# A change to a kernel

A Trainium2 kernel in raw Bass. Each change is traced through the code before it is run; then its result is given, and at the end why.

## The inputs

From the reference program:

~~~python
D_MODEL = 1024
BATCH = 1
SEQ = 512
DEPTH = 2
GRID_W = 64
CTX_LEN = 256
N_EVEN = (DEPTH + 1) // 2
N_ODD = DEPTH // 2
NORM_EPS = 1e-6
N_MOD = 6
SSD_WIDTH = D_MODEL
SSD_HEAD_DIM = 64
SSD_HEADS = SSD_WIDTH // SSD_HEAD_DIM
SSD_STATE = 128
SSD_GROUPS = 2
SSD_CONV = 3
SSD_CHUNK = 128
SSD_XBC = SSD_WIDTH + 2 * SSD_GROUPS * SSD_STATE
DT_PROJ_SCALE = 0.1
HY_WIDTH = D_MODEL
HY_SHORT = 3
HY_BANDS = 16
HY_EMB = 1 + 2 * HY_BANDS
HY_FFN = 64
HY_FAST_DECAY = 0.3
HY_SLOW_DECAY = 1.5
HY_DECAY_TARGET = 1e-2
COL_XBC = SSD_WIDTH
COL_DT = COL_XBC + SSD_XBC
COL_HY = COL_DT + 2 * SSD_HEADS
IN_COLS = COL_HY + 3 * HY_WIDTH
MIX_WIDTH = SSD_WIDTH + HY_WIDTH
ATTN_HEAD_DIM = 64
ATTN_Q_HEADS = 16
ATTN_KV_HEADS = 4
ATTN_GROUP = ATTN_Q_HEADS // ATTN_KV_HEADS
ATTN_Q_WIDTH = ATTN_Q_HEADS * ATTN_HEAD_DIM
ATTN_KV_WIDTH = ATTN_KV_HEADS * ATTN_HEAD_DIM
QKV_COLS = ATTN_Q_WIDTH + 2 * ATTN_KV_WIDTH
ATTN_SCALE = ATTN_HEAD_DIM ** -0.5
WINDOW = 128
ATTN_BLOCK = 128
~~~

The reference program's inputs, by name, type and shape:

~~~text
x: float32 [1, 512, 1024]
c: float32 [1, 1024]
ctx: float32 [1, 256, 1024]
c_ctx: float32 [1024]
ada_w: float32 [2, 1024, 6144]
ada_b: float32 [2, 6144]
norm1_g: float32 [2, 1024]
norm2_g: float32 [2, 1024]
hy_in_w: float32 [1, 1024, 5664]
ssd_conv_w: float32 [1, 3, 1536]
ssd_conv_b: float32 [1, 1536]
ssd_dt_bias: float32 [1, 2, 16]
ssd_a_log: float32 [1, 2, 16]
ssd_d: float32 [1, 16]
ssd_norm_g: float32 [1, 1024]
hy_conv_w: float32 [1, 3, 3072]
hy_conv_b: float32 [1, 3072]
hy_w1: float32 [1, 33, 64]
hy_b1: float32 [1, 64]
hy_w2: float32 [1, 64, 64]
hy_b2: float32 [1, 64]
hy_w3: float32 [1, 64, 64]
hy_b3: float32 [1, 64]
hy_w4: float32 [1, 64, 2048]
hy_freq: float32 [1, 3, 64]
hy_bias: float32 [1, 1024]
hy_out_w: float32 [1, 2048, 1024]
attn_qkv_w: float32 [1, 1024, 1536]
attn_sinks: float32 [1, 16]
attn_out_w: float32 [1, 1024, 1024]
ffn_w_in: float32 [2, 1024, 5632]
ffn_w_out: float32 [2, 2816, 1024]
final_g: float32 [1024]
~~~

## The kernel

This version passes the check below. Parts that the changes do not touch are left out, as marked.

~~~python
import concourse.bass as bass
import numpy as np
from concourse import mybir
from contextlib import ExitStack
D = 1024
LAT, CTX = 512, 256
TOK = LAT + CTX
P = 128
KT = D // P
HEADS, HD, GROUPS, STATE = 16, 64, 2, 128
XBC_BLKS = (D + 2 * GROUPS * STATE) // P
HY_FFN, HY_BANDS = 64, 16
# ... lines 13 to 15 left out
FB = FFN // P
FH = FB // 2
# ... lines 18 to 23 left out
STEPS = 2 * TOK // P
SLOTS = 3
JT = 16
HALF = JT // 2
DOWN = (6, 5)
SEGS = ((0, LAT), (LAT, TOK))
# ... lines 30 to 36 left out
VEC_W = _at
# ... lines 38 to 51 left out
    for layer in range(2):
# ... lines 53 to 55 left out
        for half in range(2):
# ... lines 57 to 59 left out
JOBS, AT = weight_jobs()
def job_blocks(kind):
    return {"ada": 0, "out0": 1, "down": 1, "v": 0}.get(kind, 2)
def plan():
    used, turn, out, last = [0, 0, 1], 0, [], None
    for kind, layer, _ in JOBS:
# ... lines 66 to 69 left out
        for u in range(n):
            pair = u if n == 2 else turn
# ... lines 72 to 79 left out
PAIR = {g: n for n, g in enumerate([g for g, job in enumerate(JOBS) if job[0] == "ada"][::2])}
G0 = AT["out0"]
SPLIT = [g for g, job in enumerate(JOBS) if job[0] != "ada"]
NTH = {g: n for n, g in enumerate(SPLIT)}
def width(g, b):
    return DOWN[b] if JOBS[g][0] == "down" else HALF
def uses(u, g):
    return sum(p == u for blocks in PLAN[:g] for p, _ in blocks) + (u == 2)
def along(values, i):
    if isinstance(i, int):
# ... lines 90 to 93 left out
class Count:
# ... lines 95 to 104 left out
    def enter(self, i, per):
        self.i, self.per, self.base = i, per, self.n
        if not isinstance(i, int):
            self.first = True
# ... lines 109 to 112 left out
def build_kernel(nc, A, out):
# ... lines 114 to 119 left out
    with ctx:
        def sb(name, shape):
            return ctx.enter_context(nc.sbuf_tensor(name, shape, f32))
# ... lines 123 to 125 left out
        Xt = sb("residual", [P, KT * TOK])
        X = Xt[:, :].rearrange("p (k t) -> p k t", k=KT)
        hn_at = -(-nc.sbuf_base // 32) * 32
        HNt = sb("normed", [P, KT * TOK])
        w_at = -(-nc.sbuf_base // 32) * 32
        W = sb("weights", [P, SLOTS, JT, P])
# ... lines 132 to 137 stand in the diff
        r_at = -(-nc.sbuf_base // 32) * 32
        R = sb("phase", [P, 29184])
        wd_at = -(-nc.sbuf_base // 32) * 32
        WD = sb("w_dt", [P, KT, 32])
        spu_at = -(-nc.sbuf_base // 32) * 32
        SPU = sb("softplus_tmp", [P, 2, 192])
        def part(name, base, at, *dims):
            return nc.alloc_sbuf_tensor_at(name, [P, *dims], f32r, offset=base + 4 * at)
        WH = part("weights_hi", r_at, 26112, 2, HALF, P)
        WL = part("weights_lo", w_at, 0, SLOTS, JT, P)
        WDH, WDL = part("w_dt_hi", spu_at, 0, KT, 32), part("w_dt_lo", wd_at, 0, KT, 32)
        HNH0 = part("normed_first_hi", x_at, 0, KT, TOK)
        YGH = part("mixed_hi", r_at, 0, 2, KT, TOK)
        YGL = [part("ssd_lo", r_at, 18432, KT, TOK), part("hyena_lo", r_at, 12288, KT, TOK)]
        HNH = part("normed_hi", r_at, 16896, KT, TOK)
        HNL = part("normed_lo", hn_at, 0, KT, TOK)
        HIDH = part("hidden_hi", r_at, 0, FH, TOK)
        HIDL = part("hidden_lo", r_at, FH * TOK, FH, TOK)
# ... lines 156 to 158 left out
        T = Tt[:, :].rearrange("p (k t) -> p k t", k=4)
# ... lines 160 to 181 left out
        G = region(12288, KT, TOK)
# ... lines 183 to 191 left out
        SSA = Tt[:, 1024:2048].rearrange("p (a c) -> p a c", a=2)
# ... lines 193 to 226 left out
        PS = ctx.enter_context(nc.psum_tensor("psum", [P, 8, 512], f32))
        PSF = PS[:, :, :].rearrange("p b c -> p (b c)")
        def pair(u):
            return PSF[:, 1024 * u:1024 * u + TOK]
# ... lines 231 to 235 left out
        def vec(name, n, w=1):
            return V[:, _cols[name] + n:_cols[name] + n + w]
# ... lines 238 to 260 left out
        (fb_ready, mlp_mm, mlp_arg, mlp_red, mlp_sin,
# ... lines 262 to 270 left out
         n_rec, n_spread, kg_rec, kg_spread, inv_ready, sq_order, wdt_in, wdt_hi, wdt_lo, row_copied, flipped, sums_ready, n_summed, hn_hi, hid_hi, hid_ready, ssq_added, mix_hi, mix_lo, at_othi, at_otlo) = (sem(n) for n in names.split())
# ... lines 272 to 289 left out
        def job_turns(eng, name, count, body, chain=None, per=0, peel=0):
            first = AT[name]
# ... lines 292 to 307 left out
        def _(sp):
            def load(gs, i, old):
                s = gs[0] % SLOTS
                for b in range(2):
                    if old == "steps":
                        sp.wait_ge(s_y, 4 * STEPS)
# ... lines 314 to 316 left out
                    sp.dma_start(W[:, s, HALF * b:HALF * b + n, :],
                                 A["wall"][along(gs, i), :, HALF * b * P:(HALF * b + n) * P].rearrange(
                                     "p (t n) -> p t n", n=P)).then_inc(w_loaded[s][b], 16)
            def run(first, end, old):
                full = (end - first) // SLOTS
                def turn(i):
                    for r in range(SLOTS):
                        load([first + n * SLOTS + r for n in range(full)], i, old)
                loops(sp, full, turn)
                for g in range(first + full * SLOTS, end):
                    load([g], 0, old)
            cuts = {0, SLOTS, G0 + 2, G0 + SLOTS, len(JOBS)}
            for g in range(1, len(JOBS)):
                if (JOBS[g][0] == "down") != (JOBS[g - 1][0] == "down"):
                    cuts.add(g)
            cuts = sorted(cuts)
            for lo, hi in zip(cuts, cuts[1:]):
                run(lo, hi, "" if lo < SLOTS else "steps" if lo == G0 + 2 else "product")
# ... lines 335 to 338 left out
        def _(pe):
            mm = pe.matmul
            def half_ready(gs, i, b):
                if JOBS[gs[0]][0] == "ada":
                    pe.wait_ge(w_loaded[gs[0] % SLOTS][b], along([16 * (g // SLOTS + 1) for g in gs], i))
                else:
                    pe.wait_ge(w_lo, along([2 * NTH[g] + b + 1 for g in gs], i))
            def pair_ready(gs, i, b):
                u = PLAN[gs[0]][b][0]
                if PLAN[gs[0]][b][1] or len(gs) > 1:
                    pe.wait_ge(pair_free[u], along([PLAN[g][b][1] for g in gs], i))
                return u
            def tiles(gs, acc, b, n, rhs, segs, first, last, by_tile=None):
# ... lines 352 to 365 stand in the diff
                    half_ready(gs, i, b)
                    u = pair_ready(gs, i, b)
                    tiles(gs, pair(u), b, KT, rhs, segs, True, True, by_tile if b == 0 else None)
                    if b == 0 and between:
                        between()
            def one_block(gs, i, rhs, segs=SEGS, by_tile=None):
                u = pair_ready(gs, i, 0)
                n0 = width(gs[0], 0)
# ... lines 374 to 380 stand in the diff
                    s = jobs[0] % SLOTS
                    for b in range(2):
                        half_ready(jobs, i, b)
                        if part == b == 0 and not (len(gs) == 1 and PAIR[gs[0]] == 0):
                            pe.wait_ge(row_copied, along([PAIR[g] for g in gs], i))
                        for k in range(2):
                            ins = mm(PS[0:2, 6, :], CS[:, 4 * part + 2 * b + k, :],
# ... lines 388 to 390 left out
            def flips(gs, i):
                if PAIR[gs[0]] == 0:
                    pe.wait_ge(c_in, 16)
                pe.wait_ge(row_copied, along([PAIR[g] + 1 for g in gs], i))
                row = ROWS[PAIR[gs[-1]] >= 8]
                for q in range(4):
                    col = along([4 * JOBS[g][2] + 2 * q + 96 * JOBS[g][1] for g in gs], i)
# ... lines 398 to 403 stand in the diff
                    pe.wait_ge(sq_ready, k + 1)
                    for a, b in segs:
                        ins = mm(NP[:, a:b], C[:, ONES, :], T[:, k % 2, a:b], start=k == 0, stop=k == KT - 1)
                    ins.then_inc(sq_mm, 1)
            def norm_sum(n, segs=SEGS):
                tiles = segs[-1][1] // P
                pe.wait_ge(sums_ready, n + 1)
                for t in range(tiles):
                    ins = mm(NS[:, 2 * t:2 * t + 2], T[:, 3, t * P:t * P + P], C[:, ONES, 0:2],
# ... lines 413 to 415 left out
                for t in range(tiles):
                    ins = mm(NP[:, t * P:t * P + P], RS[1][:, 2 * t:2 * t + 1].broadcast_to([P, P]),
# ... lines 418 to 420 left out
            early = list(range(AT["ada_a"], AT["uv"], 2))
# ... lines 422 to 430 left out
            for layer in range(3):
                if layer:
                    pe.wait_ge(mlp_sin, layer)
                for a, b in SEGS:
                    if layer == 0:
                        ins = mm(PSF[0:64, a:b], W1S[0:HY_EMB, :], ZT[0:HY_EMB, a:b], start=True, stop=True)
                    else:
                        ins = mm(PSF[0:64, a:b], WS[0:64, layer - 1, :], HF[0:64, layer - 1, a:b],
# ... lines 439 to 443 left out
            for c in range(2):
                for t in range(6):
# ... lines 446 to 450 left out
                    for j in range(2):
                        ins = mm(PS[:, 2 * (n % 2) + j, :], HF[0:64, 2, t * P:t * P + P],
# ... lines 453 to 459 left out
                for q in range(8):
                    ins = mm(PS[:, 4, 2 * q:2 * q + 2], SSA[:, q // 4, P * (q % 4):P * (q % 4) + P],
# ... lines 462 to 464 left out
                for q in range(8):
                    ins = mm(PSF[:, 2048 + P * q:2048 + P * q + P],
                             KR[1][:, 2 * q:2 * q + 1].broadcast_to([P, P]), C[:, IDENT, :], start=True, stop=True)
                ins.then_inc(kg_spread, 1)
                for f in range(6):
# ... lines 470 to 472 left out
                    for j in range(2):
# ... lines 474 to 478 left out
                        for t in ts:
                            o = (t * 512 + f * P) if lat else (2048 + (t - 4) * 256 + (f - 4) * P)
                            ins = mm(PS[:, n % 4, :], tab[:, o:o + P], SD[:, j, t, :],
# ... lines 482 to 490 left out
            def transposes_u(i, first=False):
                pe.wait_ge(u_ready, i + 1)
                if not first:
                    pe.wait_ge(tp_copied, i)
                for t in range(6):
                    ins = pe.transpose(TP[:, t * P:t * P + P], T[:, 2, t * P:t * P + P], C[:, IDENT, :])
                ins.then_inc(tp_mm, 1)
            def uv(i, gs, between=None, by_tile=None):
                def work():
                    between()
# ... lines 501 to 507 stand in the diff
            transposes_u(7)
            pe.wait_ge(tp_copied, 8)
            pe.wait_ge(t4_in, 16)
            for c in range(2):
                for f in range(6):
# ... lines 513 to 519 left out
                    for j in range(2):
                        tab = C4[:, j, :]
                        for t in ts:
                            o = (t * 512 + f * P) if lat else (2048 + (t - 4) * 256 + (f - 4) * P)
                            ins = mm(PS[:, 2 * (n % 2) + j, :], tab[:, o:o + P],
# ... lines 525 to 528 left out
            for n in range(4):
# ... lines 530 to 533 left out
                for b in range(2):
# ... lines 535 to 537 left out
                    for f in range(4):
                        for q in range(2):
                            mm(TP[:, 0:LAT], KS[:, q, f, j * P:j * P + P], C4[:, q, f * 512:f * 512 + 512],
                               start=f == 0 and q == 0, stop=f == 3 and q == 1)
                    for f in range(2):
                        for q in range(2):
                            o = 2048 + f * 256
                            ins = mm(TP[:, LAT:TOK], KS[:, q, 4 + f, j * P:j * P + P], C4[:, q, o:o + 256],
# ... lines 546 to 554 left out
            for t in range(6):
                acc = PS[:, 4, 32 * t:32 * t + 32]
# ... lines 557 to 571 left out
            for n in range(6):
# ... lines 573 to 578 left out
                if n == 2:
# ... lines 580 to 583 left out
                    mm(PS[:, 6, 192:384], C[:, ONES, :], DTS[:, 192:384], start=True, stop=True).then_inc(dec_mm, 1)
# ... lines 585 to 588 left out
            for u in range(2):
                pe.wait_ge(pair_free[u], uses(u, AT["out0"]))
# ... lines 591 to 600 left out
            def segs(s, d, b):
                pe.wait_ge(s_at, s * 4 + (b + 1))
                at_least(s_exp, s * 4 + (b - 1))
                r = b % 2
                mm(PS[:, 2 * r, :], C[:, KGTJ if d == 0 else KLTJ, :], AT2[:, r, :], start=True, stop=True)
                mm(PS[:, 2 * r + 1, :], C[:, ONES, :], AT2[:, r, :], start=True, stop=True).then_inc(s_seg, 1)
            def heads(s, d, b):
                if b == 0:
                    pe.wait_ge(s_xdt, s + 1)
# ... lines 610 to 614 left out
                for h in range(4 * b, 4 * b + 4):
                    hh = h - 4 * b
                    acc = PSF[64 * (h % 2):64 * (h % 2) + 64, 3072 + P * (h // 2):3072 + P * (h // 2) + P]
                    mm(acc, XDT[d][:, 64 * h:64 * h + 64], LEB[:, r, hh * P:hh * P + P], start=True, stop=False)
                    ins = mm(acc, HST[:, d, 64 * h:64 * h + 64], LEB[:, r, 512 + hh * P:512 + hh * P + P],
                             start=False, stop=True)
                ins.then_inc(s_y, 1)
            def states(s, d, g):
# ... lines 623 to 625 left out
                mm(PS[:, 4, :], BST[d][:, 2 + g, :], XDE[:, 512 * g:512 * g + 512], start=True, stop=True) \
                    .then_inc(s_st, 1)
            def turn(s0, chunks, last):
                for d in range(2):
                    s = s0 + d
                    more = not (last and d == 1)
                    before = (not (isinstance(s, int) and s == 0)) and not (last and d == 1)
# ... lines 633 to 644 left out
                    if more:
                        segs(s + 1, 1 - d, 1)
                    if not last:
                        states(s, d, 0)
            products_cb(0, 0, 4)
# ... lines 650 to 665 stand in the diff
                for half in range(2):
                    name = f"{layer}{half}"
# ... lines 668 to 677 stand in the diff
            def rotated(b, n):
                read([AT["qkv"] + n // 2], 0, b, pe)
                if n:
                    pe.wait_ge(q_done, n)
                mm(PS[:, 6, :], C[:, ROT, :], T[:, b, 0:LAT], start=True, stop=True).then_inc(q_rot, 1)
# ... lines 683 to 689 stand in the diff
                acc = PSF[:, 2048 + 256 * t:2048 + 256 * t + 256] if t < 4 else PS[:, 7, 256 * (t - 4):256 * (t - 3)]
                for k in range(KT):
                    wh = WH[:, k // 4, 2 * (k % 4):2 * (k % 4) + 2, :].rearrange("p a b -> p (a b)")
                    wl = WL[:, g % SLOTS, 2 * k:2 * k + 2, :].rearrange("p a b -> p (a b)")
                    h, l = HNH[:, k, t * P:t * P + P], HNL[:, k, t * P:t * P + P]
                    mm(acc, h, wh, start=k == 0, stop=False)
                    prev = mm(acc, h, wl, start=False, stop=False)
                    ins = mm(acc, l, wh, start=False, stop=k == KT - 1)
# ... lines 698 to 705 left out
            def attend(i, first):
                pe.wait_ge(at_q, i + 1)
                def scores(n):
                    b, h = divmod(n, 4)
                    lo, hi = max(b - 1, 0) * P, min(b + 2, 4) * P
                    w = hi - lo
                    c0 = 512 - w
                    r = n % 2
                    if not (first and n < 2):
# ... lines 715 to 718 left out
                    mm(S[:, c0:512], q, KG[p0:p0 + 64, lo:hi], start=True, stop=False)
                    if b > 0:
                        mm(S[:, c0:c0 + P], C[:, IDENT, :], C[:, MLEFT, :], start=False, stop=b == 3)
                    if b < 3:
                        mm(S[:, 384:512], C[:, IDENT, :], C[:, MRIGHT, :], start=False, stop=True)
                    mm(S[:, 512:768], q, KG[p0:p0 + 64, LAT:TOK], start=True, stop=True).then_inc(at_s, 1)
                def flip(n):
# ... lines 726 to 728 left out
                    if not (first and n == 0):
# ... lines 730 to 734 left out
                def values(n):
                    b, h = divmod(n, 4)
                    lo, w = max(b - 1, 0), (min(b + 2, 4) - max(b - 1, 0)) + 2
# ... lines 738 to 773 left out
        def _(act):
# ... lines 775 to 779 left out
            act.dma_start(V[:, 0:VEC_W - 2], A["vec"]).then_inc(v_in, 16)
# ... lines 781 to 795 left out
            def copy_row(gs, i):
                act.wait_ge(blocks_done, along([2 * g + 4 for g in gs], i))
                first = len(gs) == 1 and PAIR[gs[0]] == 0
                if not first:
                    act.wait_ge(flipped, along([PAIR[g] for g in gs], i))
                run(ROWS[PAIR[gs[-1]] >= 8][0:2, :], PS[0:2, 6, :], ACT.Copy).then_inc(row_copied, 1)
# ... lines 802 to 811 left out
            for c in range(2):
# ... lines 813 to 822 left out
                run(KR[0], PS[:, 4, 0:16], ACT.Sqrt, scale=0.5, bias=vec("eps", 0)).then_inc(kg_root, 1)
                act.wait_ge(kg_spread, c + 1)
                if c:
                    act.dma_start(X[:, :, :], A["xT"]).then_inc(x_in, 16)
                    act.wait_ge(kd_ev, 12)
                run(INV[:, :, :], PS[:, 4:6, :], ACT.Copy).then_inc(inv_ready, 1)
# ... lines 829 to 834 stand in the diff
            def high_parts(muls, segs=SEGS, high=HNH):
                lo, hi = segs[0][0], segs[-1][1]
                for k in range(KT):
                    act.wait_ge(n_mul, muls + k + 1)
                    run(high[:, k, lo:hi], HN[:, k, lo:hi], ACT.Copy).then_inc(hn_hi, 1)
            act.wait_ge(n_summed, 1)
            root()
            high_parts(0, high=HNH0)
            def conv_first(gs, i, b, wname, bname, blk, tbuf, wait=None):
                act.wait_ge(blocks_done, along([2 * g + 1 + b for g in gs], i))
                if wait:
                    wait()
                u = PLAN[gs[0]][b][0]
                apart()
                run(T[:, tbuf, :], pair(u), Id, scale=blk(wname), bias=blk(bname)).then_inc(cv_act, 1)
            act.wait_ge(kd_mm, 24)
            act.dma_start(C4[:, :, :], A["tab4"].rearrange("p (a b) -> p a b", a=2)).then_inc(t4_in, 16)
            def uv(gs, i, first):
                if not first:
                    copy_row([g - 2 for g in gs], i)
                for b in range(2):
                    def free():
                        if not first:
                            act.wait_ge(u_ready, i)
                    conv_first(gs, i, b, "hcw", "hcb", lambda nm: dvec(nm, (24 if nm == "hcw" else 0) + 8 + 8 * b, nm_i), b,
                               free)
                    if b == 0 and not first:
                        copy_u(i - 1)
            def copy_u(i):
                act.wait_ge(tp_mm, i + 1)
                apart()
                dst = UT[:, :, bass.ds(i, 1) if not isinstance(i, int) else slice(i, i + 1), :]
                run(dst, TP.rearrange("p (t a c) -> p t a c", t=6, a=1), ACT.Copy).then_inc(tp_copied, 1)
            firstj = AT["uv"]
            nm_i = 0
            uv([firstj], 0, True)
            with act.Fori(1, 8) as i:
                nm_i = i
                gs = [firstj + 3 * n for n in range(8)]
                uv(gs, i, False)
# ... lines 875 to 887 left out
            def z_turn(i):
                gs = [AT["z"] + 3 * n for n in range(4)]
                copy_row([g - 2 for g in gs], i)
                for b in range(2):
# ... lines 892 to 896 left out
                    run(dst, pair(b), ACT.Silu).then_inc(pair_free[b], 1)
            loops(act, 4, z_turn)
            def copy_x(blk):
# ... lines 900 to 904 left out
                run(dst, TP.rearrange("p (t c) -> p t c", t=6), ACT.Copy).then_inc(xt_copied, 1)
            def x_by_token(k):
                copy_x(k)
                if k < KT:
                    run(XBC[:, k, :], XBC[:, k, :], ACT.Copy, scale=vec("dskip", k)).then_inc(dx_ready, 1)
# ... lines 910 to 912 left out
            run(vec("alog", 0, 32), vec("alog", 0, 32), ACT.Exp).then_inc(sp_exp, 1)
            for n in range(6):
# ... lines 915 to 925 left out
                for b in range(2):
                    blk = 2 * n + b
                    read([g], 0, b, act)
                    run(XBC[:, blk, :], T[:, b, :], ACT.Silu).then_inc(xs_ready, 1)
# ... lines 930 to 936 left out
            act.wait_ge(blocks_done, 2 * G0)
            act.dma_start(X[:, :, :], A["xT"]).then_inc(x_in, 16)
            def place_b(s, d, t):
                if not (isinstance(s, int) and s < 2):
                    act.wait_ge(s_st, s * 2 - 2)
                    apart()
                run(BST[d][:, 0:2, :], XBC[:, 8:10, bass.ds(t * P, P)], ACT.Copy)
                run(BST[d][:, 2:4, :], BT[:, bass.ds(t, 1), :, :].rearrange("p a b c -> p (a b) c"),
                    ACT.Copy).then_inc(s_bst, 1)
            def turn(s0, chunks, last):
                for d in range(2):
                    s = s0 + d
                    for b in range(4):
# ... lines 950 to 952 left out
                        if not (isinstance(s, int) and s == 0 and b < 2):
                            act.wait_ge(s_y, s * 4 + (b - 1))
                        r = b % 2
                        run(LEB[:, r, :], PSF[:, 1024 * r:1024 * r + 1024], ACT.Exp).then_inc(s_exp, 1)
            act.wait_ge(xt_copied, 10)
# ... lines 958 to 978 stand in the diff
                lo, hi = segs[0][0], segs[-1][1]
                for half in range(2):
                    name = f"up{layer}{half}"
                    done = FH * (2 * layer + half)
                    def up(gs, i, r):
                        act.wait_ge(blocks_done, along([2 * g + 1 for g in gs], i))
                        act.wait_ge(pair_free[1], along([PLAN[g][1][1] for g in gs], i))
                        run(T[:, 0, lo:hi], pair(0)[:, lo:hi], ACT.Silu).then_inc(pair_free[0], 1)
                        read(gs, i, 1, act)
                        apart()
# ... lines 989 to 994 stand in the diff
            for n in range(5):
                g = AT["qkv"] + n
                w = LAT if n < 4 else TOK
                for b in range(2):
# ... lines 999 to 1002 left out
                    run(T[:, b, 0:w], pair(b)[:, 0:w], ACT.Copy).then_inc(pair_free[b], 1)
            g = AT["qkv"] + 5
            act.wait_ge(blocks_done, 2 * g + 2)
            run(VT[:, 0:4, :], PSF[:, 2048:3072].rearrange("p (t c) -> p t c", t=4), ACT.Copy).then_inc(v_done, 1)
            act.wait_ge(blocks_done, 2 * g + 2)
            run(VT[:, 4:6, :], PS[:, 7, :].rearrange("p (t c) -> p t c", t=2), ACT.Copy).then_inc(v_done, 1)
            def attend(i, first):
                act.wait_ge(q_done, 10)
                if not first:
# ... lines 1012 to 1016 left out
                run(AST[:, 200:204], V[:, bass.ds(at, 4)], ACT.Copy).then_inc(at_group, 1)
                run(KG, KD[:, bass.ds(i, 1), :].rearrange("p a b -> p (a b)"), ACT.Copy)
                run(VG[:, :, :], VT[:, :, bass.ds(i * 64, 64)], ACT.Copy)
                src = QT[:, bass.ds(i * 2, 2), :] if not isinstance(i, int) else QT[:, 2 * i:2 * i + 2, :]
                run(QG[:, :, :], src, ACT.Copy).then_inc(at_q, 1)
                act.wait_ge(at_group, i + 1)
                def probs(n):
# ... lines 1024 to 1027 left out
                    if not (first and n < 2):
# ... lines 1029 to 1034 left out
                def out_copy(b):
                    act.wait_ge(at_ot, i * 4 + (b + 1))
                    apart()
                    run(OTH[:, bass.ds(i * 2, 2), b * P:b * P + P],
                        PS[:, 7, 0:256].rearrange("p (a c) -> p a c", a=2), ACT.Copy).then_inc(at_othi, 1)
                for n in range(16 + 3):
                    if n < 16:
                        probs(n)
                    if n >= 7 and (n - 7) % 4 == 0:
                        out_copy((n - 7) // 4)
                out_copy(3)
            attend(0, True)
# ... lines 1047 to 1052 stand in the diff
        def _(dve):
            ch = Count(dve, v_ch)
            TS, TT, STT = dve.tensor_scalar, dve.tensor_tensor, dve.scalar_tensor_tensor
            def halves(ap, n):
                return ap.rearrange("p (a c) -> p a c", a=n)
# ... lines 1058 to 1062 left out
            for layer in range(3):
                dve.wait_ge(mlp_arg, layer + 1)
                h, q = HF[0:64, layer, :], T[0:64, 0, :]
                ch.link(TS(q, h, 1.0 / (2 * float(np.pi)), MAGIC, ALU.mult, ALU.add))
                ch.link(TS(q, q, MAGIC, None, ALU.subtract))
                ch.link(STT(h, q, -TWO_PI_HI, h, ALU.mult, ALU.add))
                ch.link(STT(h, q, -TWO_PI_LO, h, ALU.mult, ALU.add))
                TS(h, h, PI_IN, -PI_IN, ALU.min, ALU.max).then_inc(mlp_red, 1)
            def mods(layer, lo, hi):
                ab = V[:, _cols["ada_b"] + 48 * layer + lo:_cols["ada_b"] + 48 * layer + hi]
                return TT(MOD[:, layer, lo:hi, :], MODP[:, layer, lo:hi, :],
                          ab.unsqueeze(2).broadcast_to([P, hi - lo, 2]), ALU.add)
            def gains(which, layer, m, name):
                g = vec(name, 8 * layer, 8).unsqueeze(2).broadcast_to([P, KT, 2])
                return STT(GA[:, which, :, :], MOD[:, layer, 8 * m:8 * m + 8, :], 1.0, g, ALU.add, ALU.mult)
            def add_squares(x, lo, hi):
                ch.link(TT(T[:, 2, lo:hi], x[:, lo:hi], x[:, lo:hi], ALU.mult))
                return TT(T[:, 3, lo:hi], T[:, 3, lo:hi], T[:, 2, lo:hi], ALU.add)
# ... lines 1081 to 1113 left out
            def norm(n, which=None, layer=0, shift=0, segs=SEGS, last=False):
                lo, hi = segs[0][0], segs[-1][1]
# ... lines 1116 to 1119 left out
                for k in range(KT):
                    ch.link(TT(HN[:, k, lo:hi], X[:, k, lo:hi], NP[:, lo:hi], ALU.mult))
                    if last:
                        TS(HN[:, k, lo:hi], HN[:, k, lo:hi], vec("fin", k), None, ALU.mult).then_inc(fin_ready, 1)
# ... lines 1124 to 1128 left out
            def split_high(gs, i, b):
# ... lines 1130 to 1132 left out
                dve.tensor_copy(WH[:, b, 0:n, :], W[:, s, HALF * b:HALF * b + n, :]).then_inc(w_hi, 1)
# ... lines 1134 to 1160 left out
            def uv(i):
                gs = [AT["uv"] + 3 * n for n in range(8)]
                for b in range(2):
                    conv(gs, i, b, "hcw", 24, lambda nm, o: dvec(nm, o + 8 + 8 * b, i), i * 2 + (b + 1))
                    next_high(gs, i, b)
# ... lines 1166 to 1237 left out
            def scale_x(s, d, t):
# ... lines 1239 to 1241 left out
                TT(XDT[d].rearrange("p (h c) -> p h c", h=HEADS), at(XTF, t).rearrange("p (h c) -> p h c", h=HEADS),
                   at(DTP, t)[:, 16 * d:16 * d + 16].unsqueeze(2).broadcast_to([P, HEADS, HD]), ALU.mult) \
                    .then_inc(s_xdt, 1)
# ... lines 1245 to 1250 left out
            def weigh(s, d, t, b):
# ... lines 1252 to 1254 left out
                dve.wait_ge(s_exp, s * 4 + (b + 1))
# ... lines 1256 to 1260 left out
            def add_y(s, t, half):
                dve.wait_ge(s_y, s * 4 + (2 * half + 2))
                xs = XBC[:, 4 * half:4 * half + 4, bass.ds(t * P, P)]
                TT(xs, xs, PS[:, 6 + half, :].rearrange("p (k c) -> p k c", k=4), ALU.add).then_inc(s_yadd, 1)
# ... lines 1265 to 1297 left out
            add_y(STEPS - 1, 0, 1)
            dve.wait_ge(s_yadd, 2 * STEPS)
            dve.wait_ge(s_bst, STEPS)
            for b in range(2):
                split_high([G0], 0, b)
            for k in range(KT):
                TT(XBC[:, k, :], XBC[:, k, :], Z[:, k, :], ALU.mult).then_inc(yz_ready, 1)
            dve.wait_ge(n_sqrt, 2)
            ch.link(dve.reciprocal(T[:, 3, :], T[:, 2, :]))
            for k in range(KT):
                STT(XBC[:, k, :], XBC[:, k, :], vec("sng", k), T[:, 3, :], ALU.mult, ALU.mult).then_inc(n_mul, 1)
            def column(layer, m, k, j):
                c = k * 1 + 8 * m if not isinstance(k, int) else k + 8 * m
                return MOD[:, layer, bass.ds(c, 1), j:j + 1].rearrange("p a b -> p (a b)")
            def res(name, layer, m, segs, squares=True):
                two = name == "out1"
                lo, hi = segs[0][0], segs[-1][1]
                if squares:
                    ch.link(dve.memset(T[:, 3, lo:hi], 0.0))
                def body(gs, i, r):
                    if not two:
                        next_high(gs, i, 0)
                    for b in range(2 if two else 1):
# ... lines 1321 to 1329 left out
                        for j, (a, e) in enumerate(segs):
                            ins = STT(x[:, a:e], pair(u)[:, a:e], column(layer, m, k, j), x[:, a:e],
                                      ALU.mult, ALU.add)
                        ins.then_inc(pair_free[u], 1)
                        if squares:
                            read(gs, i, b, dve)
                            ch.link(add_squares(x, lo, hi))
                if two:
                    for r in range(4):
                        body([AT[name] + r], 0, r)
                else:
# ... lines 1341 to 1347 stand in the diff
                for half in range(2):
                    name = f"{layer}{half}"
                    done = FH * (2 * layer + half)
                    def up(gs, i, r):
                        next_high(gs, i, 0)
                        next_high(gs, i, 1)
                        read(gs, i, 0, dve)
                        TT(T[:, 1, lo:hi], T[:, 0, lo:hi], pair(1)[:, lo:hi], ALU.mult).then_inc(pair_free[1], 1)
                        dve.wait_ge(hid_hi, r + (done + 1))
                        TT(at_row(HIDL, r)[:, lo:hi], T[:, 1, lo:hi], at_row(HIDH, r)[:, lo:hi].bitcast(f32),
                           ALU.subtract).then_inc(hid_ready, 1)
                        dve.wait_ge(hid_ready, r + (done + 1))
                    job_turns(dve, "up" + name, FH, up, peel=1)
                    res("down" + name, layer, 5, segs, squares=half == 1)
            dve.wait_ge(n_mul, 2 * KT)
            dve.wait_ge(x_in, 32)
            res("out0", 0, 2, SEGS)
            feed_forward(0, 1, SEGS)
            norm(3, 2, 1, 0)
            dve.wait_ge(rope_in, 16)
            for m in range(10):
# ... lines 1369 to 1376 left out
                TT(T[:, 2, 0:LAT], PS[:, 6, :], RC[:, 1, :], ALU.mult)
                ch.link(TT(T[:, 3, 0:LAT], T[:, b, 0:LAT], RC[:, 0, :], ALU.mult))
                dst = QT[:, m, :] if m < 8 else T[:, b, 0:LAT]
                TT(dst, T[:, 3, 0:LAT], T[:, 2, 0:LAT], ALU.add).then_inc(q_done, 1)
                dve.wait_ge(q_done, m + 1)
                if m >= 8:
                    for g in range(2):
                        for half in range(2):
                            ins = dve.tensor_copy(KD[64 * half:64 * half + 64, 2 * b + g, :],
                                                  T[64 * g:64 * g + 64, b, :])
                    ins.then_inc(k_done, 1)
            def attend(i, first):
                def row_max(n):
# ... lines 1390 to 1397 left out
                    TS(AST[:, 32 + n:33 + n], AST[:, 16 + n:17 + n], -1.0, None, ALU.mult).then_inc(at_neg, 1)
# ... lines 1399 to 1440 left out
        def _(pool):
            TT = pool.tensor_tensor
            pool.memset(vec("eps", 0), EPS).then_inc(eps_ready, 1)
            def add_ssq(c):
                for t in range(6):
                    n = 6 * c + t
                    pool.wait_ge(kg_sq, n + 1)
                    acc = SSA[:, t >= 4, :]
                    if t in (0, 4):
                        if c and t == 0:
                            pool.wait_ge(kg_ssq, 1)
                        TT(acc, SQ2[:, 0, :], SQ2[:, 1, :], ALU.add).then_inc(ssq_added, 1)
                        continue
                    pool.wait_ge(ssq_added, n)
                    TT(acc, acc, SQ2[:, 0, :], ALU.add).then_inc(g_ch, 1)
                    pool.wait_ge(g_ch, n - (c * 2 + (1 if t < 4 else 2)) + 1 - 0)
                    TT(acc, acc, SQ2[:, 1, :], ALU.add).then_inc(ssq_added, 1)
# ... lines 1458 to 1465 left out
            for k in range(KT):
# ... lines 1467 to 1469 left out
                if k:
                    TT(T[:, 3, :], T[:, 3, :], T[:, 0, :], ALU.add).then_inc(sq_order, 1)
                    pool.wait_ge(sq_order, 2 * k + 1)
            pool.memset(vec("eps", 1), EPS).then_inc(sums_ready, 1)
            def low(gs, i, halves=(0, 1)):
# ... lines 1475 to 1484 left out
            def low_parts(n, segs=SEGS, high=HNH):
                lo, hi = segs[0][0], segs[-1][1]
                for k in range(KT):
                    pool.wait_ge(hn_hi, KT * n + k + 1)
                    TT(HNL[:, k, lo:hi], HN[:, k, lo:hi], high[:, k, lo:hi].bitcast(f32), ALU.subtract) \
                        .then_inc(hn_ready, 1)
# ... lines 1491 to 1494 left out
            def product(i, first):
# ... lines 1496 to 1500 left out
                TT(T[:, 2, :], T[:, 0, :], T[:, 1, :], ALU.mult).then_inc(u_ready, 1)
# ... lines 1502 to 1527 left out
            def to_end(s, d, t):
                pool.wait_ge(s_xdt, s + 1)
# ... lines 1530 to 1549 left out
            for n in range(2 * KT):
                j, k = (1, n) if n < KT else (0, n - KT)
                src = (G if j else XBC)[:, k, :]
                pool.wait_ge(mix_hi, n + 1)
                TT(YGL[j][:, k, :], src, YGH[:, j, k, :].bitcast(f32), ALU.subtract).then_inc(mix_lo, 1)
# ... lines 1555 to 1619 left out
def _layout(a):
    def tiles(w, cols):
        return w[:, cols:cols + P].reshape(-1, P, P).transpose(1, 0, 2)
# ... lines 1623 to 1625 left out
    for g, (kind, layer, n) in enumerate(JOBS):
# ... lines 1627 to 1643 left out
        elif kind == "down":
            half, blk = n
# ... lines 1646 to 1661 left out
    vec = np.zeros((P, VEC_W - 2), np.float32)
# ... lines 1663 to 1700 left out
~~~

## The check

Each version is built for the chip and then run in the instruction-level simulator with its race detector on. The run must end, and the outputs must be finite and agree with the reference within bounds. A version can fail by a data race, a semaphore race, a deadlock, NaN or inf, wrong values, a read of memory that it has not written, or a refusal by the build. The simulator fills memory that was never written with NaN and refuses most reads of bytes that still belong to an earlier tile.

## Change 1, to the kernel above

~~~diff
--- before.py
+++ after.py
@@ -132,6 +132,7 @@
         C = sb("consts", [P, 9, P])
         V = sb("vectors", [P, VEC_W])
         MOD = sb("mods", [P, 2, 48, 2])
+        MARK = sb("mark", [P, 2])
         GA = sb("gains", [P, 4, KT, 2])
         CS = sb("silu_c", [P, KT, 2])
         Tt = sb("temps", [P, 4 * TOK])
@@ -352,14 +353,16 @@
                 s = gs[0] % SLOTS
                 for k in range(n):
                     if by_tile:
-                        by_tile(k)
+                        by_tile[0](k)
                     st, en = first and k == 0, last and k == n - 1
                     high, low = rhs(k)
                     for lo, hi in segs:
                         mm(acc[:, lo:hi], WH[:, b, k, :], high[:, lo:hi], start=st, stop=False)
-                        mm(acc[:, lo:hi], WH[:, b, k, :], low[:, lo:hi], start=False, stop=False)
+                        mm(acc[:, lo:hi], WL[:, s, HALF * b + k, :], high[:, lo:hi], start=False, stop=False)
+                    if by_tile:
+                        by_tile[1](k)
                     for lo, hi in segs:
-                        ins = mm(acc[:, lo:hi], WL[:, s, HALF * b + k, :], high[:, lo:hi], start=False, stop=en)
+                        ins = mm(acc[:, lo:hi], WH[:, b, k, :], low[:, lo:hi], start=False, stop=en)
                 ins.then_inc(blocks_done, 1)
             def two_blocks(gs, i, rhs, segs=SEGS, between=None, by_tile=None):
                 for b in range(2):
@@ -374,7 +377,7 @@
                 for b in range(2):
                     half_ready(gs, i, b)
                     tiles(gs, pair(u), b, width(gs[0], b), lambda k: rhs(n0 * b + k), segs, b == 0, b == 1,
-                          by_tile and (lambda k: by_tile(n0 * b + k)))
+                          by_tile and [lambda k, wait=wait: wait(n0 * b + k) for wait in by_tile])
             def ada(gs, i):
                 for part in range(2):
                     jobs = [g + part for g in gs]
@@ -398,6 +401,8 @@
                     dst = PS[:, 7, bass.ds(col, 2)] if not isinstance(col, int) else PS[:, 7, col:col + 2]
                     ins = mm(dst, row[0:2, q * P:q * P + P], C[0:2, IDENT, 0:2], start=True, stop=True)
                 ins.then_inc(flipped, 1)
+            def waits(high, high_base, low, low_base):
+                return [lambda k: pe.wait_ge(high, high_base + k + 1), lambda k: pe.wait_ge(low, low_base + k + 1)]
             hn = lambda k: (HNH0[:, k, :], HNL[:, k, :])
             def norm_sums(segs=SEGS):
                 for k in range(KT):
@@ -501,7 +506,7 @@
                     flips([g - 2 for g in gs], i)
                 two_blocks(gs, i, hn, between=between and work, by_tile=by_tile)
                 ada([g + 1 for g in gs], i)
-            uv(0, [AT["uv"]], by_tile=lambda k: pe.wait_ge(hn_ready, k + 1))
+            uv(0, [AT["uv"]], by_tile=waits(hn_hi, 0, hn_ready, 0))
             uv(0, [AT["uv"] + 3], lambda: transposes_u(0, True))
             with pe.Fori(0, 6) as i:
                 uv(i, [AT["uv"] + 3 * (n + 2) for n in range(6)], lambda: transposes_u(i + 1))
@@ -650,16 +655,23 @@
             segs(0, 0, 0)
             segs(0, 0, 1)
             chunk_turns(pe, turn)
-            pe.wait_ge(yz_ready, 8)
-            pe.wait_ge(s_exp, 48)
+            mixed = lambda k: ((YGH[:, 1, k, :], YGL[1][:, k, :]) if k < KT else
+                               (YGH[:, 0, k - KT, :], YGL[0][:, k - KT, :]))
+            mixed_waits = waits(mix_hi, 0, mix_lo, 0)
+            half_ready([G0], 0, 0)
+            first = pair(pair_ready([G0], 0, 0))
+            tiles([G0], first, 0, KT, mixed, SEGS, True, False, mixed_waits)
             norm_sums()
-            def res_block(name, rhs, segs=SEGS, by_tile=None):
+            half_ready([G0], 0, 1)
+            tiles([G0], first, 1, KT, lambda k: mixed(KT + k), SEGS, False, True,
+                  [lambda k, wait=wait: wait(KT + k) for wait in mixed_waits])
+            def res_block(name, rhs, segs=SEGS, by_tile=None, skip=0):
                 def body(gs, i, r):
+                    if isinstance(r, int) and r < skip:
+                        return
                     one_block(gs, i, rhs, segs, by_tile if len(gs) == 1 and isinstance(r, int) and r == 0 else None)
                 job_turns(pe, name, 8, body, peel=2 if by_tile else 0)
-            res_block("out0", lambda k: ((YGH[:, 1, k, :], YGL[1][:, k, :]) if k < KT else
-                                         (YGH[:, 0, k - KT, :], YGL[0][:, k - KT, :])),
-                      by_tile=lambda k: pe.wait_ge(mix_lo, k + 1))
+            res_block("out0", mixed, by_tile=mixed_waits, skip=1)
             parts = lambda k: (HNH[:, k, :], HNL[:, k, :])
             def feed_forward(layer, n, segs):
                 norm_sum(n, segs)
@@ -668,10 +680,11 @@
                     def up(gs, i, r):
                         ready = half == 0 and isinstance(r, int) and r == 0
                         two_blocks(gs, i, parts, segs,
-                                   by_tile=(lambda k: pe.wait_ge(hn_ready, KT * n + k + 1)) if ready else None)
+                                   by_tile=waits(hn_hi, KT * n, hn_ready, KT * n) if ready else None)
                     job_turns(pe, "up" + name, FH, up, peel=1)
-                    pe.wait_ge(hid_ready, FH * (2 * layer + half + 1))
-                    res_block("down" + name, lambda k: (HIDH[:, k, :], HIDL[:, k, :]), segs)
+                    done = FH * (2 * layer + half)
+                    res_block("down" + name, lambda k: (HIDH[:, k, :], HIDL[:, k, :]), segs,
+                              by_tile=waits(hid_hi, done, hid_ready, done))
             feed_forward(0, 1, SEGS)
             norm_sum(2)
             LS = (SEGS[0],)
@@ -683,7 +696,7 @@
             for n in range(5):
                 two_blocks([AT["qkv"] + n], 0, parts, LS if n < 4 else SEGS,
                            between=(lambda: (rotated(0, 2 * n - 2), rotated(1, 2 * n - 1))) if n else None,
-                           by_tile=(lambda k: pe.wait_ge(hn_ready, 2 * KT + k + 1)) if n == 0 else None)
+                           by_tile=waits(hn_hi, 2 * KT, hn_ready, 2 * KT) if n == 0 else None)
             g = AT["qkv"] + 5
             half_ready([g], 0, 1)
             for t in range(6):
@@ -829,6 +842,8 @@
                 while early < 8:
                     copy_row([AT["ada_a"] + 2 * early], 0)
                     early += 1
+            def sqrt_table():
+                run(MARK[:, 1:2], vec("eps", 0), ACT.Sqrt)
             def root(segs=SEGS):
                 n = 2 * segs[-1][1] // P
                 run(RS[0][:, 0:n], NS[:, 0:n], ACT.Sqrt, scale=1.0 / D, bias=vec("eps", 0)).then_inc(n_sqrt, 1)
@@ -958,21 +973,21 @@
             act.wait_ge(xs_ready, XBC_BLKS)
             place_b(0, 0, 4)
             chunk_turns(act, turn)
+            act.wait_ge(s_xdt, STEPS)
+            for k in range(KT):
+                run(YGH[:, 1, k, :], G[:, k, :], ACT.Copy).then_inc(mix_hi, 1)
             for k in range(KT):
                 act.wait_ge(yz_ready, k + 1)
                 if k >= 2:
                     act.wait_ge(sq_mm, k - 1)
                 run(T[:, k % 2, :], XBC[:, k, :], ACT.Square).then_inc(sq_ready, 1)
-                if k < 4:
-                    run(YGH[:, 1, k, :], G[:, k, :], ACT.Copy).then_inc(mix_hi, 1)
             act.wait_ge(sq_mm, KT)
             run(T[:, 2, :], NP, ACT.Sqrt, scale=1.0 / D, bias=vec("eps", 0)).then_inc(n_sqrt, 1)
-            for k in range(4, KT):
-                run(YGH[:, 1, k, :], G[:, k, :], ACT.Copy).then_inc(mix_hi, 1)
             for k in range(KT):
                 act.wait_ge(n_mul, KT + k + 1)
                 run(YGH[:, 0, k, :], XBC[:, k, :], ACT.Copy).then_inc(mix_hi, 1)
             def feed_forward(layer, n, segs):
+                sqrt_table()
                 act.wait_ge(n_summed, n + 1)
                 root(segs)
                 high_parts(KT * (n + 1), segs)
@@ -989,6 +1004,7 @@
                         run(at_row(HIDH, r)[:, lo:hi], T[:, 1, lo:hi], ACT.Copy).then_inc(hid_hi, 1)
                     job_turns(act, name, FH, up, peel=1)
             feed_forward(0, 1, SEGS)
+            sqrt_table()
             act.wait_ge(n_summed, 3)
             root()
             high_parts(3 * KT)
@@ -1047,6 +1063,7 @@
             with act.Fori(1, KV) as i:
                 attend(i, False)
             feed_forward(1, 3, (SEGS[0],))
+            sqrt_table()
             act.wait_ge(n_summed, 5)
             root((SEGS[0],))
         @block.vector
@@ -1341,7 +1358,7 @@
                     peel = 2 if name == "out0" else 0
                     job_turns(dve, name, 8, body, ch, 2 * SLOTS if squares else 0, peel)
                 if squares:
-                    TS(T[:, 3, lo:hi], T[:, 3, lo:hi], 1.0, None, ALU.mult).then_inc(sums_ready, 1)
+                    dve.memset(MARK[:, 0:1], 0.0).then_inc(sums_ready, 1)
             def feed_forward(layer, n, segs):
                 norm(n + 1, 2 * layer + 1, layer, 3, segs)
                 lo, hi = segs[0][0], segs[-1][1]
~~~

### Trace

1. The hunks in order.
 - `MARK` is a new [P, 2] fp32 SBUF tensor between `MOD` and `GA`.
 - `tiles` makes `by_tile` a pair of waits. The WH×low product moves last and WL×high moves up.
 - `one_block` wraps each wait of the pair.
 - `waits` is a new helper.
 - `uv` waits on `hn_hi` and `hn_ready` from 0.
 - After the scan on PE, the waits `yz_ready` 8 and `s_exp` 48 go. The first out0 block is issued around `norm_sums()`, and `res_block` gains `skip`.
 - `up` and `down` use `waits`, the bulk `hid_ready` wait goes, and `down` gets peel 2 on PE.
 - qkv uses `waits` with base 2*KT.
 - ACT gains `sqrt_table`. The eight G copies move before the squares, behind `s_xdt` ≥ STEPS.
 - DVE replaces an in-place multiply of `T[:, 3]` by a memset of `MARK[:, 0:1]`.

2. `MARK`: who reads it? No printed line does. ACT writes column 1, DVE column 0, so the two engines never share bytes. The Sqrt reads `vec("eps", 0)`, which `root` already reads. Growth is 8 bytes, perhaps padded to 32. Printed tensors (X, W, R and others) come to roughly 206 KiB, but `VEC_W` and some tensors are left out, so no total can be formed. The tensors placed by address use `r_at`, `w_at` and `hn_at`, computed from the allocator, so they move along.

3. `tiles` arithmetic. For k=0 with st true, segment (0,512) gets WH×high with start, then WL×high adding. Segment (512,768) lies in the next bank and has its own start. WH×low then adds to both, and `stop=en` sits on that last product. Each segment is exactly one bank or half of one, so no start clears another segment's bits. The three products are unchanged. High is read only after `by_tile[0](k)`, low only after `by_tile[1](k)`.

4. Bases of `waits`. `high_parts` increments `hn_hi` eight times per norm, and `low_parts` waits `hn_hi` ≥ KT*n+k+1 before incrementing `hn_ready`. For n=0, k=0 the waits are 1 and 1; for n=1, k=7 they are 16 and 16; for qkv, k=0 they are 17 and 17; for n=3, k=7 they are 32 and 32. Every printed call agrees.

5. The hidden waits. `done = FH * (2 * layer + half)`, and DVE waits `hid_hi` ≥ r+done+1 before incrementing `hid_ready`. `DOWN` is (6, 5), so block b=0 takes k 0..5 and b=1 takes 6..10, eleven waits equal to FH = 11. Block r=0 therefore waits through done+11, and later blocks follow it on PE. Peel 2 guarantees r=0 is an int with one job. DVE keeps peel 0 for `down`, but peeling changes only how PE spells its loops; the semaphore targets come from job numbers. Could PE now wait for something DVE gives only after the bulk point? The first `down` weights' split is issued by `next_high` inside the last `up`, which waits on PE's finished blocks and on the load of those weights. No cycle appears.

6. `late` closures: `lambda k, wait=wait: wait(n0 * b + k)` takes b at call time, but `tiles` calls it in the same trip, so b is right.

7. Removed `s_exp` ≥ 48. Does anything still keep PE from overwriting banks 0-3 while ACT reads them with Exp? Before its first matmul the early block runs `by_tile[0](0)`, that is `mix_hi` ≥ 1. ACT increments `mix_hi` from a copy issued after `chunk_turns(act, turn)`. The Trainium skill (PSUM page) states ScalarE's queue is strict FIFO, so the 48 exps precede that copy. In addition, `heads` for the last block consumes LEB written by the last Exp. If instead the pair were number 2, bank 4 would matter; the `PLAN` count, whose lines are left out, decides which pair it is.

8. Removed `yz_ready` ≥ 8. `norm_sums` writes NP; could DVE still be reading banks 6 and 7 in `add_y`? Each trip waits `sq_ready` k+1, which ACT raises only after `yz_ready` k+1. DVE raises that after `dve.wait_ge(s_yadd, 2 * STEPS)`, with STEPS = 12. The chain survives.

9. Cycle test for the early block. PE needs `w_lo` for G0, `mix_hi` 1..8 and `mix_lo` 1..8, then runs `norm_sums`. DVE splits G0 right after `s_bst`, before yz. ACT's eight copies need only `s_xdt` ≥ 12, raised by DVE inside the scan. Pool's first eight subtractions need `mix_hi` 1..8. The ninth `mix_hi` needs `n_mul`, hence `n_sqrt`, hence `sq_mm` from PE, which needs just the first half. The one place undecided is Pool's `low` call for G0: if it followed the sixteen subtractions it would hang. Its line is left out; Pool's printed order does not show it after them.

10. Earlier copies into `YGH[:, 1]`. That tile is words 6144..12287 of R, written now before yz is done. What else lives there? `YGL[1]` sits at 12288 on G, and `YGL[0]` at 18432, matching XBC; WH at 26112 equals 18432 + 10*768, XBC's block 10. That suggests Z and XTF, 6144 words each, fill 0..12287. The new wait is on `s_xdt`, raised by the instruction in `scale_x` that reads XTF. With XTF at 6144 the wait covers its last reader. With Z there, DVE's `Z[:, k]` reads would race. The region lines are left out, but the choice of semaphore fits XTF only.

11. G in place. Pool overwrites G tile k as `YGL[1][:, k]` after `mix_hi` k+1, so ACT has already copied it. G's order also agrees: n = 0..7 is j=1, and ACT's first eight copies are G.

12. Memset in place of the multiply. The last `add_squares` is under `ch.link`, and the skill's VectorE page warns that DRAIN alone does not make the data visible. The link is the kernel's own semaphore chain for that, so `sums_ready` follows the finished `T[:, 3]`. Only the marker is written by the memset itself. No other reader needed the multiply, which was by 1.0.

13. Skip. `body` returns for r=0, and the early block makes the two halves with (start, no stop) and (no start, stop). Two `tiles` calls give two `blocks_done`, as `one_block` did, so counts of 2*g hold.

14. No certain fault was met. The riskiest new access is the `YGH[:, 1]` write, closed by `act.wait_ge(s_xdt, STEPS)` if XTF is under it; next is the hidden Pool order, then SBUF space. The forecast is a pass, with a data race the likeliest miss.

Verdict before the run: it passes the check (chance of passing: 76 in 100).

### Result

The version passed the check.

## Why change 1 passed

A near version deadlocked:

~~~text
DeadlockException: Deadlock detected!
simulate(): machine quiescent with 63 timeline(s) still parked — deadlock:
  core 0 I-11084: parked on SemWait { wait: SyncWait { sync_type: semaphore, id: 144, ant_name: Some("norm_sqrt"), wait_mode: sem_ge_imm, wait_value: Some(2), wait_reg: None }, receive_overhead_ns: 7 }
  core 0 I-13701: parked on SemWait { wait: SyncWait { sync_type: semaphore, id: 220, ant_name: Some("mixed_hi"), wait_mode: sem_ge_imm, wait_value: Some(3), wait_reg: None }, receive_overhead_ns: 35 }
[cut]
~~~

From that version to this one:

~~~diff
--- before.py
+++ after.py
@@ -974,4 +974,7 @@
             place_b(0, 0, 4)
             chunk_turns(act, turn)
+            act.wait_ge(s_xdt, STEPS)
+            for k in range(KT):
+                run(YGH[:, 1, k, :], G[:, k, :], ACT.Copy).then_inc(mix_hi, 1)
             for k in range(KT):
                 act.wait_ge(yz_ready, k + 1)
@@ -979,10 +982,6 @@
                     act.wait_ge(sq_mm, k - 1)
                 run(T[:, k % 2, :], XBC[:, k, :], ACT.Square).then_inc(sq_ready, 1)
-                if k < 4:
-                    run(YGH[:, 1, k, :], G[:, k, :], ACT.Copy).then_inc(mix_hi, 1)
             act.wait_ge(sq_mm, KT)
             run(T[:, 2, :], NP, ACT.Sqrt, scale=1.0 / D, bias=vec("eps", 0)).then_inc(n_sqrt, 1)
-            for k in range(4, KT):
-                run(YGH[:, 1, k, :], G[:, k, :], ACT.Copy).then_inc(mix_hi, 1)
             for k in range(KT):
                 act.wait_ge(n_mul, KT + k + 1)
~~~

The easiest place to break is the new order on PE: the first half of the first out0 block is issued before `norm_sums()`. That half waits in `mixed_waits` for `mix_hi` 1 to 8, and only afterwards can PE raise `sq_mm`.

In the near version ACT put each of the first four G copies after a square, and the last four after the Sqrt. From k=2 it ran `act.wait_ge(sq_mm, k - 1)` first, so it gave `mix_hi` 1 and 2 and then stopped on `sq_mm` 1. PE could not reach `norm_sums()` because it needed `mix_hi` 3. The message shows a wait on `mixed_hi` 3, likely PE's or Pool's at `mix_hi` n+1, and one on `norm_sqrt` 2, which fits `dve.wait_ge(n_sqrt, 2)`: DVE is stalled downstream, since the Sqrt comes after all eight sums.

Here all eight copies stand before the squares, behind only `act.wait_ge(s_xdt, STEPS)`, which DVE raises inside the scan. PE's first half can finish, `sq_mm` follows, and the second half's `mix_hi` 9 to 16 come after `n_mul`.

In the kernel before the change the same interleaving was safe because PE ran `norm_sums()` before the whole out0 block. The deciding rule, that no engine may wait ahead of what its own later work must supply, comes from the code's waits and the message.

On a chip. No chip run of this version is shown, and a pass in the simulator leaves that open.

The trace in hindsight. The forecast was right. Step 9 decided it: `mix_hi` 1 to 8 need only the scan, while the ninth needs `n_mul`, `n_sqrt` and `sq_mm`, and PE supplies `sq_mm` after the first half alone. That is the cycle the near version closed. No step that the forecast rests on is false. Step 2 is loose in one place: `hn_at` and `w_at` are taken before `MARK` is allocated, so of the three addresses it names only `r_at` moves. Recounted: STEPS is 12, 4*12 exps make 48, and the `waits` targets reach 16 for n=1 and 32 for n=3, from bases 8 and 24.

Step 9's doubt about Pool's unprinted `low` call, step 10's placing of Z and XTF, step 7's `PLAN` count and step 2's space total rested on left-out lines. The pass settles them for this check: no hang, no race, and the build had space.

To carry over. When a matmul block is moved ahead of a reduction on the same engine, list each semaphore the block waits for and check that its producer does not first wait on that reduction.
